# A change to a kernel

A Trainium2 kernel in raw Bass. Each change is traced through the code before it is run; then its result is given, and at the end why.

## The inputs

From the reference program:

~~~python
D_MODEL = 1024
BATCH = 1
SEQ = 256
DEPTH = 2
DEC_BATCH = 8
DEC_SEQ = 1
PAST_LEN = 2048
PAGE_SIZE = 128
D_CONV = D_MODEL // 2
CONV_W = 3
RET_HEADS = 4
RET_DK = 128
RET_DV = 128
D_RET = RET_HEADS * RET_DK
RET_CHUNK = 128
ROPE_BASE = 10000.0
D_FF = 3584
N_EXPERTS = 8
TOP_K = 2
D_EXPERT = 3584
D_PLE = 256
EPS = 1e-6
N_IN = 3 * D_CONV + 4 * D_RET + 2 * D_MODEL
N_DENSE = (DEPTH + 1) // 2
N_MOE = DEPTH // 2
kernel_name = "hybrid_conv_retention_moe_decoder_step"
_drawn_inputs = setup_inputs
def setup_inputs(seed: int = 0) -> dict:
    key = jax.random.key(seed)
    ks = jax.random.split(key, 32)
    f32 = jnp.float32
    nrm = lambda k, shape, scale: jax.random.normal(k, shape, f32) * scale
    gain = lambda k, shape: 1.0 + 0.02 * jax.random.normal(k, shape, f32)
    return {
        "x_prompt": nrm(ks[0], (BATCH, SEQ, D_MODEL), 1.0),
        "x_sample": nrm(ks[1], (DEC_BATCH, DEC_SEQ, D_MODEL), 1.0),
        "state_conv": nrm(ks[2], (DEPTH, DEC_BATCH, CONV_W - 1, D_CONV), 1.0),
        "state_ret": nrm(ks[3], (DEPTH, DEC_BATCH, RET_HEADS, RET_DK, RET_DV), 0.1),
        "p_prompt": nrm(ks[4], (DEPTH, BATCH, SEQ, D_PLE), 1.0),
        "p_sample": nrm(ks[5], (DEPTH, DEC_BATCH, DEC_SEQ, D_PLE), 1.0),
        "norm_mix_g": gain(ks[6], (DEPTH, D_MODEL)),
        "w_in": nrm(ks[7], (DEPTH, D_MODEL, N_IN), D_MODEL ** -0.5),
        "conv_w": nrm(ks[8], (DEPTH, CONV_W, D_CONV), CONV_W ** -0.5),
        "w_conv_out": nrm(ks[9], (DEPTH, D_CONV, D_MODEL), D_CONV ** -0.5),
        "w_ret_out": nrm(ks[10], (DEPTH, RET_HEADS * RET_DV, D_MODEL), (RET_HEADS * RET_DV) ** -0.5),
        "w_o": nrm(ks[11], (DEPTH, D_MODEL, D_MODEL), D_MODEL ** -0.5),
        "norm_ffn_g": gain(ks[12], (DEPTH, D_MODEL)),
        "w_dense_gu": nrm(ks[13], (N_DENSE, D_MODEL, 2 * D_FF), D_MODEL ** -0.5),
        "w_dense_down": nrm(ks[14], (N_DENSE, D_FF, D_MODEL), D_FF ** -0.5),
        "w_router": nrm(ks[15], (N_MOE, D_MODEL, N_EXPERTS), D_MODEL ** -0.5),
        "w_exp_gu": nrm(ks[16], (N_MOE, N_EXPERTS, D_MODEL, 2 * D_EXPERT), D_MODEL ** -0.5),
        "w_exp_down": nrm(ks[17], (N_MOE, N_EXPERTS, D_EXPERT, D_MODEL), D_EXPERT ** -0.5),
        "norm_ple_g": gain(ks[18], (DEPTH, D_MODEL)),
        "w_ple": nrm(ks[19], (DEPTH, D_PLE, D_MODEL), D_PLE ** -0.5),
        "w_ple_gate": nrm(ks[20], (DEPTH, D_MODEL, D_MODEL), D_MODEL ** -0.5),
        "norm_final_g": gain(ks[21], (D_MODEL,)),
    }
def setup_inputs(seed=0):
    import zlib
    import numpy as np
    out = dict(_drawn_inputs(seed))
    spreads = {}
    factors = {'norm_ple_g': 5.186, 'norm_final_g': 2.73}
    for name, (base, spread) in spreads.items():
        noise = np.random.default_rng([zlib.crc32(name.encode()), seed]).standard_normal(out[name].shape)
        drawn = base * np.exp(spread * noise) if base else spread * noise
        out[name] = __import__('jax').numpy.asarray(drawn.astype(out[name].dtype))
    for name, factor in factors.items():
        out[name] = (out[name] * factor).astype(out[name].dtype)
    return out
~~~

## The kernel

This version passes the check below. Parts that the changes do not touch are left out, as marked.

~~~python
import numpy as np
import concourse.bass as bass
from concourse import mybir
from contextlib import ExitStack
D = 1024
SEQ = 256
NB = 8
T = SEQ + NB
KT = D // 128
DC = 512
NH = 4
DK = 128
DR = NH * DK
DFF = 3584
NE = 8
DEPTH = 2
CW = 3
EPS = 1e-6
PAST = 2048
TT = 88
CH = 2048
RAW, CAST = 6, 3
AHEAD = 2
RING = 3
C_ID, C_ONE, C_CENT = 0, 128, 256
# ... lines 26 to 31 left out
C_TRI = C_IOTA + 128
NCONST = C_TRI + TT
GAMMA = [1.0 - 2.0 ** (-5.0 - h) for h in range(NH)]
def constants():
# ... lines 36 to 50 left out
    for h in range(NH):
        lg = float(np.log(np.float32(GAMMA[h])))
# ... lines 53 to 62 left out
    return c
def chunk_bases():
# ... lines 65 to 76 stand in the diff
MOE_CHUNKS = 42
MOE_TURNS = MOE_CHUNKS // RAW
SLOTS = 10
ITEMS = 3 * NE
def tile_bases():
# ... lines 82 to 91 stand in the diff
    return b
TB = tile_bases()
NORM_OF = {("in", 0): 0, ("ffn", 0): 1, ("ple", 0): 2, ("in", 1): 3, ("ffn", 1): 4, ("ple", 1): 5}
GAIN = {0: 0, 3: 8, 1: 16, 4: 24, 2: 32, 5: 40, 6: 48}
CONVW = 56
def program(nc, A, O):
# ... lines 98 to 101 left out
    with es:
        def sb(name, shape, dt=F32):
            return es.enter_context(nc.sbuf_tensor(name, shape, dt))
        def sem(name):
            return es.enter_context(nc.semaphore(name))
        raw = sb("raw", [128, RAW, CH])
        whi = sb("whi", [128, CAST, CH], F32R)
        wlo = sb("wlo", [128, CAST, CH], F32R)
# ... lines 110 to 112 left out
        con = sb("con", [128, NCONST])
        idr = sb("idr", [128, 128], F32R)
        vec = sb("vec", [128, 80])
        cst = sb("cst", [128, DEPTH, 4, 16])
        ph = sb("ph", [128, 4, T], F32R)
        pl = sb("pl", [128, 4, T], F32R)
# ... lines 119 to 134 left out
        PS = es.enter_context(nc.psum_tensor("PS", [128, 8, 512], F32))
# ... lines 136 to 146 left out
        tri = con[0:TT, C_TRI:C_TRI + TT]
        zt = z[:, :].rearrange("p (t c) -> p t c", c=T)
        frt = fr[:, :].rearrange("p (t c) -> p t c", c=T)
        xht = xh[:, :].rearrange("p (t c) -> p t c", c=T)
        xlt = xl[:, :].rearrange("p (t c) -> p t c", c=T)
# ... lines 152 to 173 left out
        gdiag = scr[:, 0:1024].rearrange("p (k c) -> p k c", k=KT)
        frs = sb("frs", [TT, 3, 3])
# ... lines 176 to 181 stand in the diff
        gstat = scr[0:TT, 5184:5208].rearrange("p (a n) -> p a n", a=2)
        htok_h = fr[0:TT, 0:3072].rearrange("p (t f) -> p t f", t=3)
        htok_l = fr[0:TT, 3072:6144].rearrange("p (t f) -> p t f", t=3)
# ... lines 185 to 191 left out
        wrr = sb("wrr", [128, 64])
        rt = z[0:TT, 1600:2200]
        wr2 = sb("wr2", [128, 128], F32R)
        wrh, wrl = wr2[:, 0:64], wr2[:, 64:128]
# ... lines 196 to 198 left out
        rg = sb("rg", [TT, 3, 2 + ITEMS])
# ... lines 200 to 204 left out
        in_con, in_id, in_x, in_wr = sem("in_con"), sem("in_id"), sem("in_x"), sem("in_wr")
        in_vec, in_crow, in_p, p_ready, p_lo = (sem("in_vec"), sem("in_crow"), sem("in_p"),
                                                sem("p_ready"), sem("p_lo"))
        tile_ready, tile_taken = sem("tile_ready"), sem("tile_taken")
        idr_done, pad_done = sem("idr_done"), sem("pad_done")
        p_hi = sem("p_hi")
        x_ready, xh_ready, xl_ready = sem("x_ready"), sem("xh_ready"), sem("xl_ready")
        pool_chain, dve_chain = sem("pool_chain"), sem("dve_chain")
# ... lines 213 to 218 left out
        rope_ready, bank3_ready, vT_ready, ktok_ready, vtok_ready = (
# ... lines 220 to 230 left out
        gsilu_ready, r32, r_hi, r_lo = sem("gsilu_ready"), sem("r32"), sem("r_hi"), sem("r_lo")
        gsig, a_gated, m32, m_hi, m_lo = sem("gsig"), sem("a_gated"), sem("m32"), sem("m_hi"), sem("m_lo")
# ... lines 233 to 239 stand in the diff
                                                    sem("gx_right"))
        gT_ready, gh_done, gl_done = sem("gT_ready"), sem("gh_done"), sem("gl_done")
# ... lines 242 to 245 left out
        y_ready, yh_done, yl_done = sem("y_ready"), sem("yh_done"), sem("yl_done")
        scat_ready, scat_taken, moe_done = sem("scat_ready"), sem("scat_taken"), sem("moe_done")
# ... lines 248 to 255 stand in the diff
        sgate = sb("sgate", [128, 1])
        eps_done, pprod = sem("eps_done"), sem("pprod")
# ... lines 258 to 312 left out
        def _(sp):
            def load(c, src, turns=0, width=CH):
                if not (isinstance(turns, int) and c + RAW * turns < RAW):
                    sp.wait_ge(lo_done, (turns - 1) * RAW + c + 1)
                k = src.shape[1] if len(src.shape) == 3 else 1
                dst = raw[:, c % RAW, 0:width].rearrange("p (k n) -> p k n", k=k)
                sp.dma_start(dst, src).then_inc(raw_landed[c % RAW], 16)
# ... lines 320 to 325 left out
            def rows(w, nk):
                return w.rearrange("(k p) n -> p k n", p=128)[:, 0:nk, :]
            for l in range(DEPTH):
# ... lines 329 to 347 left out
                for i in range(8):
                    at = 3 * DC + 4 * DR + 256 * i
# ... lines 350 to 356 stand in the diff
                    gu = rows(A["w_dense_gu"][0], 8)
                    dn = A["w_dense_down"][0].rearrange("(k p) n -> p k n", p=128)
                    for hf in range(2):
# ... lines 360 to 362 left out
                        with sp.Fori(0, 2) as it:
                            for s in range(6):
                                at = (s % 2) * DFF + 1792 * hf + 256 * (1 + s // 2)
                                load(c0 + 2 + s, gu[:, :, ds(it * 768 + at, 256)], it)
# ... lines 367 to 374 stand in the diff
                    moe_pass_loads(sp, load, 0)
                    sp.wait_ge(routed, 1)
# ... lines 377 to 395 left out
            def link(ins):
                n_chain[0] += 1
                ins.then_inc(pool_chain, 1)
                pool.wait_ge(pool_chain, n_chain[0])
# ... lines 400 to 481 left out
                    pool.wait_ge(tile_taken, t["ret"] + j + 1)
# ... lines 483 to 530 left out
        def ple_act(act, cast, root, split_x, l, turns=0):
            b, t = CB[l], TB[l]
            last = l == DEPTH - 1
            norm = NORM_OF["ple", l]
            def sigmoid(j):
                act.wait_ge(tile_taken, t["pg"] + j + 1)
                nc.scalar.activation(pg_tile(l, j), pg_tile(l, j), ACT.Sigmoid).then_inc(psig, 1)
            for i in range(4):
                if i > 0:
# ... lines 540 to 546 stand in the diff
                        nc.scalar.activation(gdiag[:, k, :], ident, ACT.Copy,
# ... lines 548 to 552 left out
            if not last:
                split_x(3, (6, 7))
# ... lines 555 to 575 stand in the diff
            def turned(it):
                for i in range(2):
                    act.wait_ge(gT_ready, it * 2 + i + 1)
                    nc.scalar.activation(gh[:, 512 * i:512 * i + 512], PS[:, 5 + i, :], ACT.Copy).then_inc(gh_done, 1)
            def gate(m):
                act.wait_ge(g_ready, m + 1)
                nc.scalar.activation(sgm, PS[:, 2, :], ACT.Silu, scale=srs[:, 0:1]).then_inc(sg_done, 1)
            def hi(m):
                act.wait_ge(aT_ready, m + 1)
                nc.scalar.activation(actT_h, PS[:, 4, :], ACT.Copy).then_inc(aTh_done, 1)
# ... lines 586 to 616 left out
            def item(it, back, fetch):
                group(it * 7, it * 7 + 1, back=back)
# ... lines 619 to 630 stand in the diff
                    act.wait_ge(slot_rs, 1)
                    gate(0)
# ... lines 633 to 653 left out
        def _(act):
            def cast(c, turns=0):
                act.wait_ge(raw_landed[c % RAW], 16 * (c // RAW + 1) + 16 * turns)
                if not (isinstance(turns, int) and c + RAW * turns < CAST):
                    act.wait_ge(chunk_begun, RAW * turns + c - CAST + 2)
                nc.scalar.activation(whi[:, c % CAST, :], raw[:, c % RAW, :], ACT.Copy).then_inc(hi_done, 1)
# ... lines 660 to 664 left out
            def root(norm):
                k = turn_of(norm)
                act.wait_ge(stat_ready, k + 1)
                if k > 0:
                    act.wait_ge(rstd_ready, k)
                nc.scalar.activation(sq_root[:, :], PS[:, 3, 0:T], ACT.Sqrt, bias=epsb[:, :],
                                     scale=1.0 / D).then_inc(root_ready, 1)
# ... lines 672 to 685 left out
            for l in range(DEPTH):
# ... lines 687 to 704 left out
                        act.wait_ge(tile_taken, t["gate"] + n + 1)
                        g = gate_tile(n)
                        nc.scalar.activation(g, g, ACT.Sigmoid).then_inc(gsig, 1)
                for s in range(SLOTS):
# ... lines 709 to 732 left out
                        act.wait_ge(tile_taken, t["conv"])
# ... lines 734 to 742 left out
                    if s == 8:
                        act.wait_ge(r32, l + 1)
                        nc.scalar.activation(fr[:, 0:4 * T], Qt, ACT.Copy).then_inc(r_hi, 1)
# ... lines 746 to 750 left out
                def m_round(j):
                    act.wait_ge(m32, 8 * l + j + 1)
                    nc.scalar.activation(frt[:, 8 + j, :], zt[:, j, :], ACT.Copy).then_inc(m_hi, 1)
# ... lines 754 to 781 stand in the diff
            act.wait_ge(frs_ready, 1)
# ... lines 783 to 833 left out
        def ple_dve(dve, v, cast, recip, take, split_x, l, turns=0):
            b, t = CB[l], TB[l]
            last = l == DEPTH - 1
            def add(j):
                n = 8 * l + j
                dve.wait_ge(psig, n + 1)
                v.tensor_tensor(pg_tile(l, j), zt[:, 20 + j, :], pg_tile(l, j), ALU.mult).then_inc(pprod, 1)
                dve.wait_ge(pprod, n + 1)
                v.tensor_tensor(x[:, j, :], x[:, j, :], pg_tile(l, j), ALU.add).then_inc(x_ready, 1)
                dve.wait_ge(x_ready, n + 1)
            def mine(j):
                take(t["pg"] + j, pg_tile(l, j), rstd[:, :])
            for i in range(4):
                if i > 0:
                    mine(2 * i - 1)
                    add(2 * i - 2)
# ... lines 850 to 856 stand in the diff
                mine(2 * i)
# ... lines 858 to 862 left out
            if not last:
                split_x(24, 3, 6)
# ... lines 865 to 880 stand in the diff
            ex = rt[:, 60:66].rearrange("p (t e) -> p t e", t=3)
            idf = rt[:, 66:90].rearrange("p (t e) -> p t e", t=3)
            den, rden = rt[:, 90:93], rt[:, 93:96]
            gt = rt[:, 96:102].rearrange("p (t e) -> p t e", t=3)
            eq = rt[:, 102:150].rearrange("p (i t e) -> p i t e", i=2, t=3)
# ... lines 886 to 893 stand in the diff
            dve.wait_ge(dve_chain, n_chain[0])
# ... lines 895 to 910 stand in the diff
                ins.then_inc(dve_chain, 1)
# ... lines 912 to 920 stand in the diff
            link(v.tensor_tensor(posm[:, :, 0:NE], posm[:, :, 0:NE], mask, ALU.mult))
            link(v.tensor_scalar(posm[:, :, 0:NE], posm[:, :, 0:NE], -10000.0, None, ALU.add))
            def select(it):
                for i in range(3):
# ... lines 925 to 941 stand in the diff
            v.tensor_copy(passes[:, 0:1], cnt[:, 9:10]).then_inc(dve_chain, 1)
            for ps in range(1, 3):
                v.tensor_scalar(posm[:, :, NE * ps:NE * ps + NE], posm[:, :, 0:NE], -128.0 * ps, None,
# ... lines 945 to 955 stand in the diff
                    v.tensor_tensor(gl[:, 512 * i:512 * i + 512], PS[:, 5 + i, :],
                                    gh[:, 512 * i:512 * i + 512].bitcast(F32), ALU.subtract).then_inc(gl_done, 1)
            def outputs(it):
                for i in range(2):
                    dve.wait_ge(yh_done, it * 2 + i + 1)
                    v.scalar_tensor_tensor(yl[:, 512 * i:512 * i + 512], PS[:, i, :], sgate[:, 0:1],
                                           yh[:, 512 * i:512 * i + 512].bitcast(F32),
                                           ALU.mult, ALU.subtract).then_inc(yl_done, 1)
# ... lines 964 to 1025 left out
            def item(it, back, fetch):
# ... lines 1027 to 1030 left out
                group(it * 7 + 5, it * 7 + 6, fetch=fetch, tail=fetch is None)
            dve.wait_ge(routed, 1)
# ... lines 1033 to 1040 stand in the diff
            dve.wait_ge(slot_rs, 1)
            product(0)
# ... lines 1043 to 1062 left out
        def _(dve):
            v = nc.vector
            n_chain = [0]
            def link(ins):
                n_chain[0] += 1
                ins.then_inc(dve_chain, 1)
                dve.wait_ge(dve_chain, n_chain[0])
            def cast(c, turns=0):
                dve.wait_ge(hi_done, RAW * turns + c + 1)
                v.tensor_tensor(wlo[:, c % CAST, :], raw[:, c % RAW, :],
                                whi[:, c % CAST, :].bitcast(F32), ALU.subtract).then_inc(lo_done, 1)
# ... lines 1074 to 1078 left out
            def newton(y, ms, last=None):
                link(v.tensor_tensor(ms, ms, y, ALU.mult))
                link(v.scalar_tensor_tensor(ms, ms, -0.5, y, ALU.mult, ALU.mult))
                if last is None:
                    link(v.scalar_tensor_tensor(y, ms, 1.5, y, ALU.add, ALU.mult))
                else:
                    v.scalar_tensor_tensor(y, ms, 1.5, y, ALU.add, ALU.mult).then_inc(last, 1)
# ... lines 1086 to 1094 left out
            def recip(norm):
                k = turn_of(norm)
                dve.wait_ge(root_ready, k + 1)
                v.tensor_scalar(nwt[:, :], PS[:, 3, 0:T], 1.0 / D, EPS, ALU.mult, ALU.add).then_inc(ms_ready, 1)
                link(v.reciprocal(rstd[:, :], sq_root[:, :]))
                dve.wait_ge(ms_ready, k + 1)
                newton(rstd[:, :], nwt[:, :], rstd_ready)
                dve.wait_ge(rstd_ready, k + 1)
# ... lines 1103 to 1125 left out
            for l in range(DEPTH):
# ... lines 1127 to 1234 left out
                        dve.wait_ge(tile_taken, t["gate"])
                    if s >= 2:
                        for n in (2 * s - 4, 2 * s - 3):
                            take(t["gate"] + n, gate_tile(n), rstd[:, :])
# ... lines 1239 to 1243 left out
                for i in range(2):
                    for j in range(4 * i, 4 * i + 4):
# ... lines 1246 to 1250 left out
                        dve.wait_ge(tile_ready, p + 1)
                        v.tensor_tensor(rg_, PS[:, p % RING, 0:T], rg_, ALU.mult).then_inc(tile_taken, 1)
                        if j >= 2:
# ... lines 1254 to 1264 stand in the diff
                        p = t["o"] + j
                        dve.wait_ge(tile_ready, p + 1)
                        v.tensor_tensor(x[:, j, :], PS[:, p % RING, 0:T], x[:, j, :], ALU.add).then_inc(tile_taken, 1)
                        dve.wait_ge(tile_taken, p + 1)
                    split_x(8 * (1 + 3 * l), fn, 2 * i)
# ... lines 1270 to 1275 stand in the diff
            v.tensor_tensor(nwt[:, :], x[:, 6, :], x[:, 6, :], ALU.mult).then_inc(sq2_ready, 1)
            v.tensor_tensor(sq_root[:, :], x[:, 7, :], x[:, 7, :], ALU.mult).then_inc(sq2_ready, 1)
# ... lines 1278 to 1286 left out
        def x_split(n8):
# ... lines 1288 to 1311 stand in the diff
            pe.wait_ge(sq_ready, 5)
# ... lines 1313 to 1340 stand in the diff
                    for n, tok in enumerate((htok_h, htok_l)):
# ... lines 1342 to 1345 left out
            def turn_operands(it):
                for h, done in enumerate((gx_left, gx_right)):
                    pe.wait_ge(done, it + 1)
# ... lines 1349 to 1447 left out
            def item(it, back, fetch):
# ... lines 1449 to 1452 left out
                group(it * 7 + 5, it * 7 + 6, fetch=fetch, tail=fetch is None)
# ... lines 1454 to 1467 stand in the diff
            pe.wait_ge(gl_done, 2)
# ... lines 1469 to 1495 left out
            for i in range(1, 4):
                c = CB[1]["pg"] + i
                ready(c, turns)
                for h in range(2):
# ... lines 1500 to 1502 left out
                    for k in range(KT):
                        at = 256 * k + 128 * h
# ... lines 1505 to 1511 left out
        def _(pe):
            mm = nc.tensor.matmul
            def ready(c, turns=0):
                pe.wait_ge(lo_done, RAW * turns + c + 1)
            def free(p, turns12=0):
                if p >= RING:
                    pe.wait_ge(tile_taken, p - RING + 1 + turns12)
                return PS[:, p % RING, 0:T]
            def three(out, wh, wl, ah, al, first, last, begins=False):
                ins = mm(out, wh, ah, start=first, stop=False)
                if begins:
# ... lines 1523 to 1529 stand in the diff
                    out = free(p + n, turns12)
                    for k in range(nk):
                        if each is not None and n == 0:
                            pe.wait_ge(each[0], each[1][k])
                        at = k * W + n * 128
# ... lines 1535 to 1543 stand in the diff
                    for k in ks:
                        if n == 0:
# ... lines 1546 to 1557 stand in the diff
                    for n in ns:
                        at = 256 * k + 128 * n
# ... lines 1560 to 1564 left out
            def tile_lo(c, p, n):
                for k in range(KT):
                    at = 256 * k + 128 * n
# ... lines 1568 to 1603 left out
            def stat(norm):
                pe.wait_ge(sq_ready, norm + 1)
                if norm > 0:
                    pe.wait_ge(ms_ready, turn_of(norm))
                shared = norm in (0, 5)
                if shared:
                    pe.wait_ge(sq2_ready, 1 + norm // 5)
                    mm(PS[:, 3, 0:T], ones, nwt[:, :], start=True, stop=False)
                mm(PS[:, 3, 0:T], ones, sacc[:, :], start=not shared, stop=True).then_inc(stat_ready, 1)
# ... lines 1613 to 1631 left out
            for l in range(DEPTH):
                b, t = CB[l], TB[l]
                if l == 0:
                    first_in()
                    for i in range(2, 14):
                        in_chunk(i)
                        if i == 4:
                            pe.wait_ge(in_p, 64)
                            pe.wait_ge(tile_taken, t["in"] + 6)
                            for j in range(4):
                                for k in range(3):
                                    ins = nc.tensor.transpose(PS[:, 4 + j, TT * k:TT * k + TT],
                                                              ptok[:, k, 128 * j:128 * j + 128],
# ... lines 1645 to 1651 stand in the diff
                            chunk(b["in"] + 2 + s, t["in"] + 4 + 2 * s, 8, 2, xht, xlt, turns=it, turns12=12 * it)
                pe.wait_ge(ms_ready, turn_of(NORM_OF["in", l]) + 1)
# ... lines 1654 to 1660 left out
                pe.wait_ge(tile_taken, t["in"] + 24)
                for s in range(SLOTS):
# ... lines 1663 to 1727 left out
                    else:
                        chunk(b["gate"] + s - 2, t["gate"] + 2 * s - 4, 8, 2, xht, xlt)
# ... lines 1730 to 1739 stand in the diff
                        if hf == 0:
# ... lines 1741 to 1744 left out
                        with pe.Fori(0, 2) as it:
                            for s in range(6):
                                chunk(c0 + 2 + s, t0 + 4 + 2 * s, 8, 2, xht, xlt, turns=it, turns12=12 * it)
# ... lines 1748 to 1753 stand in the diff
            pe.wait_ge(gdiag_done, KT)
            pe.wait_ge(ms_ready, 5)
            pe.wait_ge(tile_taken, TB[1]["pg"] + 8)
            for k in range(KT):
                if k == 6:
                    pe.wait_ge(sq_ready, 7)
                    pe.wait_ge(sq2_ready, 4)
# ... lines 1761 to 1776 left out
def kernel(**inputs):
# ... lines 1778 to 1780 left out
    arrays, A, O = {}, {}, {}
# ... lines 1782 to 1785 left out
        A[name] = nc.dram_tensor(f"in_{name}", a.shape, mybir.dt.from_np(a.dtype), kind="ExternalInput").ap()
    for name, shape in _OUTS:
        O[name] = nc.dram_tensor(f"out_{name}", shape, mybir.dt.float32, kind="ExternalOutput").ap()
# ... lines 1789 to 1791 left out
~~~

## The check

Each version is built for the chip and then run in the instruction-level simulator with its race detector on. The run must end, and the outputs must be finite and agree with the reference within bounds. A version can fail by a data race, a semaphore race, a deadlock, NaN or inf, wrong values, a read of memory that it has not written, or a refusal by the build. The simulator fills memory that was never written with NaN and refuses most reads of bytes that still belong to an earlier tile.

## Change 1, to the kernel above

~~~diff
--- before.py
+++ after.py
@@ -65,12 +65,11 @@
     b, at = [], 0
     for l in range(DEPTH):
         s = {}
-        for name, n in (("in", 14), ("conv", 2), ("gate", 8), ("ret", 2), ("pw", 1), ("o", 4)):
+        order = [("in", 14), ("conv", 2), ("gate", 8), ("ret", 2), ("o", 4)]
+        order += [("ffn", 44), ("pw", 1), ("pg", 4)] if l == 0 else [("pw", 1), ("ffn", 0), ("pg", 4)]
+        for name, n in order:
             s[name] = at
             at += n
-        s["ffn"] = at
-        s["pg"] = at + (44 if l == 0 else 0)
-        at = s["pg"] + 4
         b.append(s)
     return b
 CB = chunk_bases()
@@ -82,10 +81,10 @@
     b, at = [], 10
     for l in range(DEPTH):
         s = {}
-        rows = [("in", 28), ("conv", 8), ("gate", 16), ("ret", 8), ("pw", 8), ("o", 8)]
+        rows = [("in", 28), ("conv", 8), ("gate", 16), ("ret", 8), ("o", 8)]
         if l == 0:
             rows += [("gu0", 28), ("down0", 8), ("gu1", 28), ("down1", 8)]
-        for name, n in rows + [("pg", 8)]:
+        for name, n in rows + [("pw", 8), ("pg", 8)]:
             s[name] = at
             at += n
         b.append(s)
@@ -176,6 +175,12 @@
         FIN_BANK = ((3, 4), (5, 6), (7, 0))
         LAST_BANK = (5, 6, 2, 3, 4, 5, 6, 2)
         PG_BANK = (0, 1, 2, 4, 5, 6, 1, 2)
+        PW1 = TB[1]["pw"]
+        PW_BANK = ((PW1 - 3) % RING, (PW1 - 2) % RING)
+        TOKL_BANK = (5, 6, (PW1 - 1) % RING)
+        TOKENS = [(t, h) for h in range(2) for t in range(3)]
+        def pw_bank(p):
+            return PW_BANK[(p - PW1) % 2] if PW1 <= p < PW1 + 8 else p % RING
         def bank_of(p):
             j = p - TB[1]["pg"]
             return PG_BANK[j] if 0 <= j < 8 else p % RING
@@ -233,7 +238,8 @@
         f_silu, f_act, f_hi, f_lo = sem("f_silu"), sem("f_act"), sem("f_hi"), sem("f_lo")
         psig = sem("psig")
         wr_hi, wr_lo = sem("wr_hi"), sem("wr_lo")
-        tok_ready, tokh_done, tokl_done = sem("tok_ready"), sem("tokh_done"), sem("tokl_done")
+        tokh_ready, tokl_ready, tokh_done, tokl_done = (sem("tokh_ready"), sem("tokl_ready"),
+                                                        sem("tokh_done"), sem("tokl_done"))
         logit_ready, route_act, route_dve, rank_ready, routed = (
             sem("logit_ready"), sem("route_act"), sem("route_dve"), sem("rank_ready"), sem("routed"))
         sel_ready, gath_ready, gx_left, gx_right = (sem("sel_ready"), sem("gath_ready"), sem("gx_left"),
@@ -248,8 +254,8 @@
         gdiag_done, finT_ready, frs_ready, out_left, out_right, out_sent = (
             sem("gdiag_done"), sem("finT_ready"), sem("frs_ready"), sem("out_left"),
             sem("out_right"), sem("out_sent"))
-        sq2_ready, lgT_ready, lgT_done, count_ready = (sem("sq2_ready"), sem("lgT_ready"),
-                                                       sem("lgT_done"), sem("count_ready"))
+        sq2_ready, lgT_ready, lgT_done = sem("sq2_ready"), sem("lgT_ready"), sem("lgT_done")
+        tokx_done = sem("tokx_done")
         sq_root = sb("sq_root", [128, T])
         nwt = sb("nwt", [128, T])
         epsb = sb("epsb", [128, 1])
@@ -350,7 +356,6 @@
                     load(b["gate"] + i, win[:, :, at:at + 256])
                 for i in range(2):
                     load(b["ret"] + i, rows(A["w_ret_out"][l], 4)[:, :, 512 * i:512 * i + 512])
-                load(b["pw"], rows(A["w_ple"][l], 2))
                 for i in range(4):
                     load(b["o"] + i, rows(A["w_o"][l], 8)[:, :, 256 * i:256 * i + 256])
                 if l == 0:
@@ -367,8 +372,10 @@
                         for i in range(8):
                             load(c0 + 14 + i, dn[:, 14 * hf:14 * hf + 14, 128 * i:128 * i + 128],
                                  width=14 * 128)
+                    load(b["pw"], rows(A["w_ple"][l], 2))
                     ple_loads(sp, load, rows, l, 0)
                 else:
+                    load(b["pw"], rows(A["w_ple"][l], 2))
                     up, down = moe_views()
                     for s in range(4):
                         load(b["ffn"] + s, up(slice(0, 1), s, 0))
@@ -540,7 +547,7 @@
                     sigmoid(2 * i - 1)
                 if not (last and i + AHEAD >= 4):
                     cast(b["pg"] + i + AHEAD, turns)
-                if i == 0:
+                if last and i == 0:
                     root(norm)
                 if last and i == 1:
                     for k in range(KT):
@@ -555,21 +562,35 @@
         def after(eng, sem_, n):
             if not (isinstance(n, int) and n <= 0):
                 eng.wait_ge(sem_, n)
-        def moe_act(act, cast, root, split_x):
+        def moe_act(act, cast, root, split_x, take_pw):
             b = CB[1]["ffn"]
-            act.wait_ge(in_wr, 16)
-            nc.scalar.activation(wrh[:, :], wrr[:, :], ACT.Copy).then_inc(wr_hi, 1)
+            def token(n):
+                tile, h = TOKENS[n]
+                act.wait_ge(tokh_ready, n + 1)
+                nc.scalar.activation(htok_h[:, tile, 512 * h:512 * h + 512],
+                                     PS[0:TT, 3 + n % 2, :], ACT.Copy).then_inc(tokh_done, 1)
+            token(0)
+            token(1)
+            act.wait_ge(tile_taken, PW1)
+            take_pw(0)
+            take_pw(1)
+            token(2)
+            token(3)
+            take_pw(2)
             act.wait_ge(logit_ready, 1)
             nc.scalar.activation(rt[:, 0:3], PS[0:TT, 7, 24:27], ACT.Sqrt, bias=epsb[0:TT, :],
                                  scale=1.0 / D).then_inc(route_act, 1)
-            def token(i):
-                act.wait_ge(tok_ready, 2 * i + 1)
-                nc.scalar.activation(htok_h[:, i // 2, 512 * (i % 2):512 * (i % 2) + 512],
-                                     PS[0:TT, 3 + i % 2, :], ACT.Copy).then_inc(tokh_done, 1)
-            for i in range(6):
-                token(i)
-            act.wait_ge(route_dve, 1)
+            token(4)
+            token(5)
+            tile, h = TOKENS[5]
+            act.wait_ge(tokl_ready, 6)
+            nc.scalar.activation(htok_l[:, tile, 512 * h:512 * h + 512],
+                                 PS[0:TT, TOKL_BANK[2], :], ACT.Copy).then_inc(tokx_done, 1)
+            cast(CB[1]["pw"] + AHEAD)
+            take_pw(3)
+            act.wait_ge(route_dve, 2)
             nc.scalar.activation(rt[:, 60:66], rt[:, 54:60], ACT.Exp).then_inc(route_act, 1)
+            take_pw(4)
             def gathered(it):
                 act.wait_ge(gath_ready, it * 2 + 1)
                 nc.scalar.activation(gx[:, 0:512], PS[:, 5, :], ACT.Copy).then_inc(gx_left, 1)
@@ -619,12 +640,15 @@
                 with act.Fori(0, 4) as j:
                     group(it * 7 + 1 + j, it * 7 + 2 + j)
                 group(it * 7 + 5, it * 7 + 6, fetch=fetch, tail=fetch is None)
+            gathered(0)
+            take_pw(5)
+            turned(0)
+            take_pw(6)
+            take_pw(7)
             act.wait_ge(routed, 1)
             n = act.value_load(passes[0:1, 0:1], min_val=1, max_val=3)
             most = act.value_load(passes[0:1, 1:2], min_val=NE - 2, max_val=ITEMS - 2)
             last = most + 1
-            gathered(0)
-            turned(0)
             for s in range(4):
                 cast(b + s + AHEAD)
                 if s == 1:
@@ -754,28 +778,31 @@
                 def take_pw(j):
                     p = t["pw"] + j
                     act.wait_ge(tile_ready, p + 1)
-                    nc.scalar.activation(zt[:, 20 + j, :], PS[:, p % RING, 0:T], ACT.Copy).then_inc(tile_taken, 1)
+                    nc.scalar.activation(zt[:, 20 + j, :], PS[:, pw_bank(p), 0:T], ACT.Copy).then_inc(tile_taken, 1)
                 for i in range(2):
                     cast(b["ret"] + i + AHEAD)
-                    for j in range(4 * i, 4 * i + 4 - i):
+                    for j in range(4 * i, 4 * i + 4):
                         m_round(j)
-                act.wait_ge(tile_taken, t["pw"])
-                take_pw(0)
-                m_round(7)
-                take_pw(1)
-                take_pw(2)
-                cast(b["pw"] + AHEAD)
-                for j in range(3, KT):
-                    take_pw(j)
                 for i in range(4):
                     cast(b["o"] + i + AHEAD)
+                    if l == 1 and i == 0:
+                        act.wait_ge(in_wr, 16)
+                        act.wait_ge(vtok_ready, 16)
+                        nc.scalar.activation(wrh[:, :], wrr[:, :], ACT.Copy).then_inc(wr_hi, 1)
                     split_x(NORM_OF["ffn", l], range(max(2 * i - 1, 0), 2 * i + 1))
                 split_x(NORM_OF["ffn", l], (7,))
                 if l == 0:
                     dense_act(act, cast, root, split_x)
+                    act.wait_ge(tile_taken, t["pw"])
+                    for j in range(5):
+                        take_pw(j)
+                    root(NORM_OF["ple", 0])
+                    for j in range(5, KT):
+                        take_pw(j)
+                    cast(b["pw"] + AHEAD)
                     ple_act(act, cast, root, split_x, 0)
                 else:
-                    moe_act(act, cast, root, split_x)
+                    moe_act(act, cast, root, split_x, take_pw)
             act.wait_ge(stat_ready, 6)
             nc.scalar.activation(frs[:, 0, :], PS[0:TT, 1, 0:3], ACT.Sqrt, bias=epsb[0:TT, :],
                                  scale=1.0 / D).then_inc(root_ready, 1)
@@ -850,7 +877,7 @@
                     add(2 * i - 1)
                 if not (last and i + AHEAD >= 4):
                     cast(b["pg"] + i + AHEAD, turns)
-                if i == 0:
+                if last and i == 0:
                     recip(NORM_OF["ple", l])
                 if i > 0 and not last:
                     split_x(24, 3, 2 * i - 2)
@@ -865,16 +892,15 @@
                 split_x(24, 3, 7)
         def moe_dve(dve, v, cast, recip, take, split_x, link, n_chain, newton, more_squares):
             b = CB[1]["ffn"]
-            dve.wait_ge(wr_hi, 1)
-            v.tensor_tensor(wrl[:, :], wrr[:, :], wrh[:, :].bitcast(F32), ALU.subtract).then_inc(wr_lo, 1)
+            def token_rest(n):
+                tile, h = TOKENS[n]
+                dve.wait_ge(tokl_ready, n + 1)
+                v.tensor_copy(htok_l[:, tile, 512 * h:512 * h + 512],
+                              PS[0:TT, TOKL_BANK[n % 3], :]).then_inc(tokl_done, 1)
+            for n in range(3):
+                token_rest(n)
             dve.wait_ge(lgT_ready, 1)
             v.tensor_copy(lgT, PS[0:NE, 7, 0:T]).then_inc(lgT_done, 1)
-            dve.wait_ge(route_act, 1)
-            v.memset(rg[:, :, 1:2], 0.0).then_inc(dve_chain, 1)
-            n_chain[0] += 1
-            link(v.tensor_scalar(rt[:, 232:235], PS[0:TT, 7, 24:27], 1.0 / D, EPS, ALU.mult, ALU.add))
-            link(v.reciprocal(rg[:, :, 0], rt[:, 0:3]))
-            newton(rg[:, :, 0], rt[:, 232:235])
             lg = rt[:, 3:27].rearrange("p (t e) -> p t e", t=3)
             top = rt[:, 27:51].rearrange("p (t e) -> p t e", t=3)
             dif = rt[:, 54:60].rearrange("p (t e) -> p t e", t=3)
@@ -886,8 +912,8 @@
             mask = rt[:, 150:174].rearrange("p (t e) -> p t e", t=3)
             gm = rt[:, 174:222].rearrange("p (i t e) -> p i t e", i=2, t=3)
             cnt = rt[0:1, 222:232]
-            link(v.tensor_tensor(lg, PS[0:TT, 7, 0:24].rearrange("p (t e) -> p t e", t=3),
-                                 rg[:, :, 0:1].to_broadcast([TT, 3, 8]), ALU.mult))
+            dve.wait_ge(logit_ready, 1)
+            link(v.tensor_copy(lg, PS[0:TT, 7, 0:24].rearrange("p (t e) -> p t e", t=3)))
             for i in range(3):
                 v.max(top[:, i, :], lg[:, i, :]).then_inc(dve_chain, 1)
             n_chain[0] += 3
@@ -895,16 +921,8 @@
             for i in range(3):
                 v.max_index(idx[:, i, :], top[:, i, :], lg[:, i, :]).then_inc(dve_chain, 1)
             n_chain[0] += 3
-            v.tensor_tensor(dif, top[:, :, 0:2], top[:, :, 0:1].to_broadcast([TT, 3, 2]),
-                            ALU.subtract).then_inc(route_dve, 1)
             dve.wait_ge(dve_chain, n_chain[0])
             link(v.tensor_copy(idf[:, :, :], idx[:, :, :]))
-            def token_rest(i):
-                dve.wait_ge(tok_ready, 2 * i + 2)
-                dve.wait_ge(tokh_done, i + 1)
-                v.tensor_copy(htok_l[:, i // 2, 512 * (i % 2):512 * (i % 2) + 512],
-                              PS[0:TT, 5 + i % 2, :]).then_inc(tokl_done, 1)
-            token_rest(0)
             for i in range(2):
                 ins = v.tensor_tensor(eq[:, i], iota8.unsqueeze(1).to_broadcast([TT, 3, 8]),
                                       idf[:, :, i:i + 1].to_broadcast([TT, 3, 8]), ALU.is_equal)
@@ -912,9 +930,9 @@
             n_chain[0] += 2
             dve.wait_ge(dve_chain, n_chain[0])
             v.tensor_tensor(mask, eq[:, 0], eq[:, 1], ALU.add).then_inc(route_dve, 1)
-            for i in range(1, 6):
-                token_rest(i)
-            dve.wait_ge(route_dve, 2)
+            token_rest(3)
+            token_rest(4)
+            dve.wait_ge(route_dve, 1)
             dve.wait_ge(rank_ready, 1)
             link(v.tensor_scalar(posm[:, :, 0:NE], PS[0:TT, 7, 32:56].rearrange("p (t e) -> p t e", t=3),
                                  10000.0, None, ALU.add))
@@ -925,17 +943,15 @@
                     v.tensor_scalar(sel[:, i, :], iota, posm[:, i, it if isinstance(it, slice) else ds(it, 1)],
                                     None, ALU.is_equal).then_inc(sel_ready, 1)
             select(slice(0, 1))
-            dve.wait_ge(route_act, 2)
-            link(v.tensor_tensor(den, ex[:, :, 0], ex[:, :, 1], ALU.add))
-            link(v.reciprocal(rden, den))
-            link(v.tensor_tensor(gt, ex, rden.unsqueeze(2).to_broadcast([TT, 3, 2]), ALU.mult))
-            for i in range(2):
-                link(v.tensor_tensor(gm[:, i], eq[:, i], gt[:, :, i:i + 1].to_broadcast([TT, 3, 8]), ALU.mult))
-            for ps in range(3):
-                v.tensor_tensor(rg[:, :, 2 + NE * ps:2 + NE * ps + NE], gm[:, 0], gm[:, 1], ALU.add).then_inc(dve_chain, 1)
-            n_chain[0] += 3
-            dve.wait_ge(count_ready, 1)
-            link(v.max(cnt[:, 0:8], PS[0:1, 0, 0:8]))
+            dve.wait_ge(route_act, 1)
+            v.memset(rg[:, :, 1:2], 0.0).then_inc(dve_chain, 1)
+            n_chain[0] += 1
+            link(v.tensor_scalar(rt[:, 232:235], PS[0:TT, 7, 24:27], 1.0 / D, EPS, ALU.mult, ALU.add))
+            link(v.reciprocal(rg[:, :, 0], rt[:, 0:3]))
+            newton(rg[:, :, 0], rt[:, 232:235])
+            link(v.tensor_tensor(dif, top[:, :, 0:2], top[:, :, 0:1].to_broadcast([TT, 3, 2]), ALU.subtract))
+            v.tensor_tensor(dif, dif, rg[:, :, 0:1].to_broadcast([TT, 3, 2]), ALU.mult).then_inc(route_dve, 1)
+            link(v.max(cnt[:, 0:8], PS[0:1, 7, 64:72]))
             link(v.tensor_scalar(cnt[:, 8:9], cnt[:, 0:1], 128.5, 1.0, ALU.is_gt, ALU.add))
             link(v.scalar_tensor_tensor(cnt[:, 9:10], cnt[:, 0:1], 256.5, cnt[:, 8:9], ALU.is_gt, ALU.add))
             v.tensor_scalar(passes[:, 1:2], cnt[:, 9:10], float(NE), -2.0, ALU.mult, ALU.add).then_inc(dve_chain, 1)
@@ -945,11 +961,23 @@
                                 ALU.add).then_inc(dve_chain, 1)
             v.tensor_scalar(posm[:, :, ITEMS:ITEMS + 1], posm[:, :, 0:1], -384.0, None, ALU.add).then_inc(dve_chain, 1)
             n_chain[0] += 5
-            dve.wait_ge(dve_chain, n_chain[0])
-            dve.nop().then_inc(routed, 1)
             def gathered(it):
                 dve.wait_ge(gath_ready, it * 2 + 2)
                 v.tensor_copy(gx[:, 512:1024], PS[:, 6, :]).then_inc(gx_right, 1)
+            gathered(0)
+            dve.wait_ge(route_act, 2)
+            link(v.tensor_tensor(den, ex[:, :, 0], ex[:, :, 1], ALU.add))
+            link(v.reciprocal(rden, den))
+            link(v.tensor_tensor(gt, ex, rden.unsqueeze(2).to_broadcast([TT, 3, 2]), ALU.mult))
+            for i in range(2):
+                v.tensor_tensor(gm[:, i], eq[:, i], gt[:, :, i:i + 1].to_broadcast([TT, 3, 8]), ALU.mult).then_inc(dve_chain, 1)
+            n_chain[0] += 2
+            dve.wait_ge(dve_chain, n_chain[0])
+            for ps in range(3):
+                v.tensor_tensor(rg[:, :, 2 + NE * ps:2 + NE * ps + NE], gm[:, 0], gm[:, 1], ALU.add).then_inc(dve_chain, 1)
+            n_chain[0] += 3
+            dve.wait_ge(dve_chain, n_chain[0])
+            dve.nop().then_inc(routed, 1)
             def turned(it):
                 for i in range(2):
                     dve.wait_ge(gh_done, it * 2 + i + 1)
@@ -1033,8 +1061,8 @@
             n = dve.value_load(passes[0:1, 0:1], min_val=1, max_val=3)
             most = dve.value_load(passes[0:1, 1:2], min_val=NE - 2, max_val=ITEMS - 2)
             last = most + 1
-            gathered(0)
             turned(0)
+            cast(CB[1]["pw"] + AHEAD)
             rescale(0)
             for s in range(4):
                 cast(b + s + AHEAD)
@@ -1254,11 +1282,12 @@
                             m_rest(j - 2)
                 m_rest(6)
                 m_rest(7)
-                cast(b["pw"] + AHEAD)
-                dve.wait_ge(tile_taken, t["o"])
                 fn = NORM_OF["ffn", l]
                 for i in range(4):
                     cast(b["o"] + i + AHEAD)
+                    if l == 1 and i == 0:
+                        dve.wait_ge(wr_hi, 1)
+                        v.tensor_tensor(wrl[:, :], wrr[:, :], wrh[:, :].bitcast(F32), ALU.subtract).then_inc(wr_lo, 1)
                     if i > 0:
                         split_x(8 * (1 + 3 * l), fn, 2 * i - 1)
                     for j in (2 * i, 2 * i + 1):
@@ -1270,6 +1299,9 @@
                 split_x(8 * (1 + 3 * l), fn, 7)
                 if l == 0:
                     dense_dve(dve, v, cast, recip, take, split_x)
+                    recip(NORM_OF["ple", 0])
+                    cast(b["pw"] + AHEAD)
+                    dve.wait_ge(tile_taken, t["pg"])
                     ple_dve(dve, v, cast, recip, take, split_x, 0)
                 else:
                     moe_dve(dve, v, cast, recip, take, split_x, link, n_chain, newton, more_squares)
@@ -1288,24 +1320,61 @@
             return xl_ready, [n8 + k + 1 for k in range(KT)]
         def pw_pe(chunk, l):
             b, t = CB[l], TB[l]
-            chunk(b["pw"], t["pw"], 2, 8, ph[:, 2 * l:2 * l + 2, :], pl[:, 2 * l:2 * l + 2, :])
+            chunk(b["pw"], t["pw"], 2, 8, ph[:, 2 * l:2 * l + 2, :], pl[:, 2 * l:2 * l + 2, :], norm=2, at_tile=4)
         def ple_pe(pe, chunk, stat, l, turns=0):
             b, t = CB[l], TB[l]
             for i in range(4):
                 ah, al = (ph2t, pl2t) if l == 0 else (xht, xlt)
                 chunk(b["pg"] + i, t["pg"] + 2 * i, 8, 2, ah, al, turns=turns,
-                      each=(x_split({0: 16, 1: 40}[l]) if i == 0 else None),
-                      norm=2 if (l, i) == (0, 0) else None)
+                      each=(x_split({0: 16, 1: 40}[l]) if i == 0 else None))
         def moe_pe(pe, ready, three, chunk, stat):
             mm = nc.tensor.matmul
             b = CB[1]["ffn"]
+            PWC = CB[1]["pw"]
+            def pw_tile(j):
+                if j == 0:
+                    ready(PWC)
+                pe.wait_ge(tile_taken, PW1 - 2 + j if j < 2 else PW1 + j - 1)
+                for k in range(2):
+                    at = 1024 * k + 128 * j
+                    ins = three(PS[:, pw_bank(PW1 + j), 0:T], whi[:, PWC % CAST, at:at + 128],
+                                wlo[:, PWC % CAST, at:at + 128], ph[:, 2 + k, :], pl[:, 2 + k, :],
+                                k == 0, k == 1, j == 0 and k == 0)
+                ins.then_inc(tile_ready, 1)
+            def token(src, bank, n):
+                tile, h = TOKENS[n]
+                for k in range(4):
+                    ins = mm(PS[0:TT, bank, 128 * k:128 * k + 128],
+                             src[:, 4 * h + k, TT * tile:TT * tile + TT], idr[:, :], start=True, stop=True)
+                return ins
+            def token_hi(n):
+                if n > 1:
+                    pe.wait_ge(tokh_done, n - 1)
+                token(xht, 3 + n % 2, n).then_inc(tokh_ready, 1)
+            def token_lo(n):
+                if n > 2:
+                    pe.wait_ge(tokl_done, n - 2)
+                elif n == 2:
+                    pe.wait_ge(tile_taken, PW1)
+                token(xlt, TOKL_BANK[n % 3], n).then_inc(tokl_ready, 1)
+            pe.wait_ge(idr_done, 1)
+            pw_tile(0)
+            token_hi(0)
+            token_hi(1)
+            pe.wait_ge(xl_ready, 32 + 4)
+            token_lo(0)
+            token_lo(1)
+            token_lo(2)
+            pw_tile(1)
+            token_hi(2)
             pe.wait_ge(wr_lo, 1)
-            pe.wait_ge(idr_done, 1)
             for k in range(KT):
                 pe.wait_ge(xl_ready, 32 + k + 1)
                 ins = three(PS[0:NE, 7, 0:T], wrh[:, 8 * k:8 * k + 8], wrl[:, 8 * k:8 * k + 8],
                             xht[:, k, :], xlt[:, k, :], k == 0, k == KT - 1)
             ins.then_inc(lgT_ready, 1)
+            token_hi(3)
+            pw_tile(2)
             pe.wait_ge(lgT_done, 1)
             for i in range(3):
                 nc.tensor.transpose(PS[0:TT, 7, 8 * i:8 * i + 8], lgT[:, TT * i:TT * i + TT], con[0:8, C_ID:C_ID + 8])
@@ -1313,28 +1382,23 @@
             for i in range(3):
                 ins = mm(PS[0:TT, 7, 24 + i:25 + i], sacc[:, TT * i:TT * i + TT], ones[:, 0:1], start=True, stop=True)
             ins.then_inc(logit_ready, 1)
-            def places():
-                pe.wait_ge(route_dve, 2)
-                mask = rt[:, 150:174].rearrange("p (t e) -> p t e", t=3)
-                for i in range(3):
-                    for j in range(i + 1):
-                        ins = mm(PS[0:TT, 7, 32 + 8 * i:40 + 8 * i], tri if j == i else con[0:TT, C_ONE:C_ONE + TT],
-                           mask[:, j, :], start=j == 0, stop=j == i)
-                ins.then_inc(rank_ready, 1)
-                pe.wait_ge(tile_taken, TB[1]["o"] + 8)
-                for j in range(3):
-                    ins = mm(PS[0:TT, 0, 0:8], con[0:TT, C_ONE:C_ONE + TT], mask[:, j, :], start=j == 0, stop=j == 2)
-                ins.then_inc(count_ready, 1)
-            for i in range(6):
-                for (src, bank, done) in ((xht, 3 + i % 2, tokh_done), (xlt, 5 + i % 2, tokl_done)):
-                    if i > 1:
-                        pe.wait_ge(done, i - 1)
-                    for k in range(4):
-                        ins = mm(PS[0:TT, bank, 128 * k:128 * k + 128],
-                                 src[:, 4 * (i % 2) + k, TT * (i // 2):TT * (i // 2) + TT], idr[:, :],
-                                 start=True, stop=True)
-                    ins.then_inc(tok_ready, 1)
-            places()
+            token_lo(3)
+            token_lo(4)
+            token_hi(4)
+            token_hi(5)
+            token_lo(5)
+            pw_tile(3)
+            pe.wait_ge(route_act, 1)
+            pe.wait_ge(route_dve, 1)
+            mask = rt[:, 150:174].rearrange("p (t e) -> p t e", t=3)
+            for i in range(3):
+                for j in range(i + 1):
+                    mm(PS[0:TT, 7, 32 + 8 * i:40 + 8 * i], tri if j == i else con[0:TT, C_ONE:C_ONE + TT],
+                       mask[:, j, :], start=j == 0, stop=j == i)
+            for j in range(3):
+                ins = mm(PS[0:TT, 7, 64:72], con[0:TT, C_ONE:C_ONE + TT], mask[:, j, :], start=j == 0, stop=j == 2)
+            ins.then_inc(rank_ready, 1)
+            pw_tile(4)
             def gather(it):
                 pe.wait_ge(sel_ready, it * 3 + 3)
                 for h in range(2):
@@ -1454,14 +1518,19 @@
             def boundary(it):
                 group(it * 7 + 6, it * 7 + 7, fetch=it + 1, new=True, last=True)
             pe.wait_ge(tokh_done, 6)
-            pe.wait_ge(tokl_done, 6)
+            pe.wait_ge(tokl_done, 5)
+            pe.wait_ge(tokx_done, 1)
             gather(0)
+            pw_tile(5)
             turn_operands(0)
+            pw_tile(6)
+            pw_tile(7)
             pe.wait_ge(routed, 1)
             table(0)
             n = pe.value_load(passes[0:1, 0:1], min_val=1, max_val=3)
             most = pe.value_load(passes[0:1, 1:2], min_val=NE - 2, max_val=ITEMS - 2)
             last = most + 1
+            pe.wait_ge(tile_taken, TB[1]["pg"])
             pe.wait_ge(gh_done, 2)
             pe.wait_ge(gl_done, 1)
             up(b, 0, 2, 0)
@@ -1523,7 +1592,7 @@
                     ins.then_inc(chunk_begun, 1)
                 mm(out, wh, al, start=False, stop=False)
                 return mm(out, wl, ah, start=False, stop=last)
-            def chunk(c, p, nk, nt, ah, al, turns=0, turns12=0, each=None, norm=None):
+            def chunk(c, p, nk, nt, ah, al, turns=0, turns12=0, each=None, norm=None, at_tile=0):
                 ready(c, turns)
                 W = nt * 128
                 for n in range(nt):
@@ -1535,9 +1604,9 @@
                         ins = three(out, whi[:, c % CAST, at:at + 128], wlo[:, c % CAST, at:at + 128],
                                     ah[:, k, :], al[:, k, :], k == 0, k == nk - 1, n == 0 and k == 0)
                     ins.then_inc(tile_ready, 1)
-                    if n == 0 and norm is not None:
+                    if n == at_tile and norm is not None:
                         stat(norm)
-            def chunk_late(c, p, each, norm):
+            def chunk_late(c, p, each, norm, ah, al):
                 ready(c)
                 outs = [free(p), free(p + 1)]
                 def some(n, ks):
@@ -1546,12 +1615,13 @@
                             pe.wait_ge(each[0], each[1][k])
                         at = k * 256 + n * 128
                         ins = three(outs[n], whi[:, c % CAST, at:at + 128], wlo[:, c % CAST, at:at + 128],
-                                    xht[:, k, :], xlt[:, k, :], k == 0, k == 7, n == 0 and k == 0)
+                                    ah[:, k, :], al[:, k, :], k == 0, k == 7, n == 0 and k == 0)
                     return ins
                 some(0, range(6))
                 some(1, range(6))
                 some(0, (6, 7)).then_inc(tile_ready, 1)
-                stat(norm)
+                if norm is not None:
+                    stat(norm)
                 some(1, (6, 7)).then_inc(tile_ready, 1)
             def tiles_hi(c, p, ks, ns):
                 for k in ks:
@@ -1645,7 +1715,7 @@
                                                               con[0:TT, C_ID:C_ID + TT])
                             ins.then_inc(p_ready, 1)
                 else:
-                    chunk_late(b["in"], t["in"], x_split(24), 3)
+                    chunk_late(b["in"], t["in"], x_split(24), 3, xht, xlt)
                     chunk(b["in"] + 1, t["in"] + 2, 8, 2, xht, xlt)
                     with pe.Fori(0, 2) as it:
                         for s in range(6):
@@ -1730,10 +1800,9 @@
                 pe.wait_ge(r_lo, l + 1)
                 for i in range(2):
                     chunk(b["ret"] + i, t["ret"] + 4 * i, 4, 4, frt[:, 0:4, :], frt[:, 4:8, :])
-                pw_pe(chunk, l)
-                for i in range(4):
-                    chunk(b["o"] + i, t["o"] + 2 * i, 8, 2, frt[:, 8:16, :], frt[:, 16:24, :],
-                          each=(m_lo, [8 * l + k + 1 for k in range(8)]) if i == 0 else None)
+                chunk_late(b["o"], t["o"], (m_lo, [8 * l + k + 1 for k in range(8)]), None, frt[:, 8:16, :], frt[:, 16:24, :])
+                for i in range(1, 4):
+                    chunk(b["o"] + i, t["o"] + 2 * i, 8, 2, frt[:, 8:16, :], frt[:, 16:24, :])
                 if l == 0:
                     for hf in range(2):
                         c0, t0 = b["ffn"] + 22 * hf, t[f"gu{hf}"]
@@ -1748,6 +1817,7 @@
                         for i in range(8):
                             chunk(c0 + 14 + i, t[f"down{hf}"] + i, 14, 1, frt[:, 0:14, :], frt[:, 14:28, :],
                                   each=(f_lo, [7 * hf + k // 2 + 1 for k in range(14)]) if i == 0 else None)
+                    pw_pe(chunk, l)
                     ple_pe(pe, chunk, stat, 0)
                 else:
                     moe_pe(pe, ready, three, chunk, stat)
~~~

### Trace

1. Hunks in order.
 - chunk_bases and tile_bases: "pw" moves behind "ffn" in layer 0 and behind "o" in layer 1.
 - Bank constants: PW_BANK, TOKL_BANK, TOKENS, pw_bank.
 - Semaphores: tok_ready splits into tokh_ready and tokl_ready, count_ready goes, tokx_done comes.
 - SP loads: pw moves.
 - ple_act and ple_dve: root and recip run only when `last`.
 - moe_act, moe_dve, moe_pe: tokens, pw tiles and routing are interleaved; logits stay unscaled and the scale moves to `dif`; counts move from bank 0 to bank 7 columns 64:72.
 - ACT and DVE layer loops: wrh and wrl are formed in the "o" loop, and pw is taken after the dense part.
 - PE: `at_tile`, and chunk_late for "o".

2. Numbers. Layer 0 tiles start at 10 and take 28+8+16+8+8+28+8+28+8+8+8 = 156, so layer 1 starts at 166. There o is 226..233, PW1 = 234 and pg = 242. PW_BANK = (231%3, 232%3) = (0, 1) and TOKL_BANK = (5, 6, 2). Chunks: layer 0 has o at 26, ffn at 30, pw at 74, pg at 75. Layer 1 has o at 105..108, pw at 109, ffn at 110. Loads follow that order.

3. Are layer 0 casts complete? The dense part with AHEAD 2 reaches chunk 75 by its pattern (its lines are left out), `cast(b["pw"] + AHEAD)` gives 76, and ple gives 77 onward. Cast 76 waits chunk_begun 75, met when PE begins chunk 74. No gap.

4. Can stat(2) lock up? PE issues it after pw tile 4, which needs tile_taken pw+2. ACT takes tiles 0..4 before root, and PE tile 5 needs only pw+3. DVE's recip waits for root_ready, then tile_taken t["pg"]. ACT's takes start after tile_taken t["pw"], so the two incrementers of tile_taken are ordered. This part moves forward.

5. chunk_late on "o": banks p%3 and (p+1)%3 differ, so the two open groups do not clear each other's bits. m_lo waits cover k 0..7 before use. `free(p + 1)` asks for tiles up to p-2, which DVE takes without needing "o". DVE finishes m_rest(7) before its cast of o+2. Clean.

6. wrh in the "o" loop waits in_wr 16 and vtok_ready 16. The vtok_ready increments are left out, so whether 16 is reached cannot be read here. wrl follows wr_hi, and PE waits wr_lo before the router matmuls.

7. token_hi(0) has no xh wait of its own. pw_tile(0) waits tile_taken 232, which is DVE's add of o tile 5. DVE issues that after its split of x tile 3, which subtracts xh and so should have waited on ACT's xh (the split body is left out). token_hi(0) and (1) read only k 0..3. token_lo(0) waits xl_ready 36, the same k range. token_hi(3) reads k 4..7 after xl_ready 40.

8. Slots of the tokens. Hi uses banks 3 and 4 with tokh_done n-1. Lo 3, 4 and 5 reuse banks 5, 6 and 2 after tokl_done 1, 2 and 3. token_lo(2) waits tile_taken 234, which frees bank 2 from tile 233. ACT drains lo 5 and signals tokx_done; `pe.wait_ge(tokx_done, 1)` precedes gather. The fr region is rewritten only after PE has passed the "o" matmuls that read it.

9. pw tiles. j=0 waits 232 and j=1 waits 233, freeing tiles 231 and 232. j=2 waits 235, j=4 waits 237, j=7 waits 240. ACT's take 5 comes before turned(0), so PE's tile 7 is not starved. Cast 112 would overwrite slot 1, but it waits chunk_begun 111, after every pw tile. ph and pl are now read later; whether a left-out view shares them is not visible.

10. Routing cycle. PE waits route_act 1 and route_dve 1, then gives rank_ready. DVE reaches it after token_rest(4), with tokl_ready 5 already given. ACT takes pw 3, then waits route_dve 2, which DVE gives after route_act 1. gather(0) needs sel_ready 3, and gx_left and gx_right need no routed. No deadlock.

11. Values. Unscaled logits keep their order, since the row scale is positive. `dif` is multiplied by rg[:, :, 0:1] before Exp, which gives the same softmax. newton's links finish before that read. The three count matmuls on columns 64:72 start their own group after the rank groups in bank 7; nothing later accumulates into the cleared columns.

12. Who reads bank 7 after logit_ready? ACT: `act.wait_ge(logit_ready, 1)` then Sqrt of `PS[0:TT, 7, 24:27]`. DVE: `dve.wait_ge(logit_ready, 1)` then `v.tensor_copy(lg, PS[0:TT, 7, 0:24]...)`. Before the change DVE waited `route_act, 1`, the increment of that very Sqrt. That wait now stands far lower, in front of the memset of rg.

13. Does anything else order the pair? ACT arrives after token(3) and take_pw(2), DVE after lgT_done; both are then held by the same semaphore. No DVE wait before the copy depends on the Sqrt, and no ACT wait before the Sqrt depends on the copy. Both touch partitions 0..87 of bank 7. The Trainium skill's PSUM page says ScalarE and VectorE on one bank and quadrant at once collide, two reads at disjoint columns included, raising an error and mostly returning wrong data. So the hazard is real although the bytes are disjoint.

14. Is it an isolated spot? The bank 3 pair is ordered: recip waits root_ready before its own PSUM read, though that read needs no root result. gathered uses banks 5 and 6 apart; turned and outputs wait for the hi half. PE's new `pe.wait_ge(route_act, 1)` protects bank 7 from PE's write against ACT's read, but nothing protects DVE's read from it. DVE's later reads of bank 7 come after route_act 1.

15. Weighing. The counts, slots and semaphore chains come out consistent. The one fault in printed lines is the unordered ACT and DVE read of bank 7, released by one semaphore. The forecast is a PSUM bank conflict. The main doubt is whether the check counts two reads at disjoint columns; lesser doubts are vtok_ready 16 and views over ph and pl.

Verdict before the run: it fails with a data race (chance of passing: 46 in 100).

### Result

The version failed with a data race.

~~~text
PsumBankConflict: PSUM bank conflict (core 0): Activation READ(PS) and the earlier DVE READ(PS) both use PSUM bank 7, partitions 0-31, and nothing orders them: the earlier instruction is DVE instruction #625 and engine Activation is only synchronized with DVE instructions through #624.
Prior Instruction I-4269 : DVE TensorCopy wait:S[logit_ready]>=1 out=[dt.float32@z_52_set+1603:[[7392, 88], [1, 24]]] in=[dt.float32@PS_set+3584:[[4096, 88], [1, 24]]]  update:S[dve_chain]++1
Current Instruction I-2171 : ACT Activation wait:S[logit_ready]>=1 out=[dt.float32@z_52_set+1600:[[7392, 88], [1, 3]]] in=[dt.float32@PS_set+3608:[[4096, 88], [1, 3]], dt.float32@epsb_set:[[1, 88], [1, 1]], 0.0009765625, 0] func=ActivationFunctionType.Sqrt  update:S[route_act]++1
~~~

## Trying a fix

Step 12 of the trace found this fault and step 13 showed why it counts. DVE instruction #625, I-4269, is the copy of columns 0:24 into `lg`; I-2171 is the Sqrt on columns 24:27. Both carry only `logit_ready` >= 1. The copy has to wait again for `route_act` 1.

~~~diff
--- before.py
+++ after.py
@@ -914,4 +914,5 @@
             cnt = rt[0:1, 222:232]
             dve.wait_ge(logit_ready, 1)
+            dve.wait_ge(route_act, 1)
             link(v.tensor_copy(lg, PS[0:TT, 7, 0:24].rearrange("p (t e) -> p t e", t=3)))
             for i in range(3):
~~~

The Sqrt increments `route_act`, so the copy starts only after that read of bank 7 ends. No cycle appears: ACT reaches the Sqrt through token(3) and take_pw(2), which need nothing that DVE does after the copy. The second `route_act` increment follows `route_dve` 2, which DVE gives later, so the new wait cannot race with it. The remaining risk is a later fault that this one hid, in left-out views or banks; a pass is the likelier outcome. Chance of passing: 77 in 100.

The patched version passed the check.

The run confirms that waiting for the Sqrt orders the two reads; the patched version was not run on a chip. The patch cures the fault. It gives up a small part of the change: the copy of the logits, and the `v.max` and `v.max_index` behind it, may no longer overlap the Sqrt. The lower `dve.wait_ge(route_act, 1)` before the memset of `rg` now adds nothing and could go.

## Why change 1 failed

The deciding rule comes from the Trainium skill's PSUM page: two engines on one bank and 32-partition quadrant at once collide, two reads at disjoint columns included. Before the change, DVE's wait for `route_act` 1 stood above its read of the logits and kept the two apart. A chip can raise the collision error and return wrong data if the two overlap in time (not run).

The trace in hindsight. The forecast was right, and by the true cause. Step 12 decided it by finding the wait moved below the copy, and step 13 by showing that no other wait orders the pair. The result settles step 15's main doubt: the checker does count two reads at disjoint columns. Step 6 (`vtok_ready` 16), step 9 (views over `ph` and `pl`) and part of step 7 (the split body) rested on left-out lines, and step 3 rested on the unprinted dense casts. The failure does not test them, but the patched version keeps those lines and passed.

To carry over. When a change removes a data dependence and moves or drops its semaphore wait, check whether that wait also kept two engines apart on one PSUM bank and quadrant, even where both only read and their columns are disjoint.
